# A change to a kernel

A Trainium2 kernel in raw Bass. Each change is traced through the code before it is run; then its result is given, and at the end why.

## The inputs

From the reference program:

~~~python
D_MODEL = 1024
BATCH = 1
SEQ = 256
DEPTH = 2
CHUNK = 64
Q_BLOCK = 128
HEAD_DIM = 64
EPS = 1e-6
NEG_INF = -1e30
A_HEADS = 8
A_KV_HEADS = 2
A_GROUP = A_HEADS // A_KV_HEADS
A_WINDOW = 128
A_WIN_CHUNKS = A_WINDOW // CHUNK
B_HEADS = 8
IDX_HEADS = 8
IDX_DIM = 32
TOPK_MAX = 256
C_HEADS = 8
C_Q_LORA = 384
C_KV_LORA = 256
C_NOPE = 64
C_ROPE = 32
C_V = 64
ROPE_BASE = 10000.0
NUM_BUCKETS = 32
MAX_DISTANCE = 128
N_BRANCH = 3
BRANCH_W = A_HEADS * HEAD_DIM
XA_HEADS = 4
XA_HEAD_DIM = D_MODEL // XA_HEADS
N_MEM = 256
D_FF = 3584
N_EXPERTS = 8
TOP_K_EXPERTS = 2
IN_SPLITS = (A_HEADS * HEAD_DIM, A_KV_HEADS * HEAD_DIM, A_KV_HEADS * HEAD_DIM,
             B_HEADS * HEAD_DIM, HEAD_DIM, HEAD_DIM,
             IDX_HEADS * IDX_DIM, IDX_DIM, IDX_HEADS,
             C_Q_LORA, C_KV_LORA, C_ROPE,
             N_BRANCH * D_MODEL)
IN_COLS = sum(IN_SPLITS)
kernel_name = "chunk_causal_hybrid_gated_mixers_moe"
~~~

The reference program's inputs, by name, type and shape:

~~~text
x: float32 [1, 256, 1024]
mem: float32 [1, 256, 1024]
rel_bias: float32 [32, 16]
norm_mix: float32 [2, 1024]
w_in: float32 [2, 1024, 5448]
sinks: float32 [2, 8]
mla_q_norm: float32 [2, 384]
mla_kv_norm: float32 [2, 256]
mla_w_uq: float32 [2, 384, 768]
mla_w_ukv: float32 [2, 256, 1024]
w_branch: float32 [2, 3, 512, 1024]
w_out: float32 [2, 1024, 1024]
norm_xa: float32 [2, 1024]
norm_mem: float32 [2, 1024]
xa_wq: float32 [2, 1024, 1024]
xa_wkv: float32 [2, 1024, 2048]
xa_wo: float32 [2, 1024, 1024]
norm_ffn: float32 [2, 1024]
ffn_w_gu: float32 [1, 1024, 7168]
ffn_w_down: float32 [1, 3584, 1024]
moe_w_router: float32 [1, 1024, 8]
moe_b_router: float32 [1, 8]
moe_w_gu: float32 [1, 8, 1024, 7168]
moe_w_down: float32 [1, 8, 3584, 1024]
final_norm: float32 [1024]
~~~

## The kernel

This version passes the check below. Parts that the changes do not touch are left out, as marked.

~~~python
from contextlib import ExitStack, contextmanager
import numpy as np
import concourse.bass as bass
from concourse import mybir
F32 = mybir.dt.float32
F32R = mybir.dt.float32r
I32 = mybir.dt.int32
ALU = mybir.AluOpType
ACT = mybir.ActivationFunctionType
AX = mybir.AxisListType
P = 128
S = 256
NT = S // P
D = 1024
KD = D // P
# ... lines 16 to 18 left out
TAKEN = -3e38
# ... lines 20 to 26 left out
F = 3584
E = 8
# ... lines 29 to 40 left out
C_IDENT, C_IOTA, C_TRI, C_ONES = 0, 128, 256, 384
C_COS, C_SIN, N_CONST = 512, 544, 576
# ... lines 43 to 66 left out
class Tally:
    def __init__(self, nc, ctx, known):
        self.nc, self.ctx, self.known = nc, ctx, known
        self.total, self.steps, self.per_trip = {}, {}, {}
# ... lines 71 to 76 left out
        self.total[s] = 0
        self.names[s] = name
        return s
    def mark(self, sem, *step, by=1):
        self.total[sem] += by
        self.last = (self.names[sem], self.total[sem], self.loop)
        if step:
            self.steps[step] = self.last
        return by
# ... lines 86 to 96 left out
    def at(self, *step):
        if self.known is None:
            return 1
        name, value, loop = self.known[0][step]
        if loop is None or loop != self.loop:
            return value
        return (self.pair if name in self.by_pair else self.i) * self.known[1][(loop, name)] + value
    @contextmanager
    def perhaps(self):
        after = dict(self.total)
        yield
        self.total = after
# ... lines 109 to 120 left out
    def trips(self, eng, loop, n):
        before = dict(self.total)
# ... lines 123 to 127 left out
        for sem in self.total:
# ... lines 129 to 133 left out
    def pairs(self, eng, loop, n):
        before = dict(self.total)
# ... lines 136 to 141 left out
        for sem in self.total:
# ... lines 143 to 166 left out
    def product(l, name, source, rows, col, cols, step=512):
# ... lines 168 to 203 left out
def mixer_stream(gu, down):
    out = []
    def columns(name, col, width, first):
# ... lines 207 to 219 left out
def trunk(nc, a, out, consts, onehot, known):
    with ExitStack() as ctx:
        tally = Tally(nc, ctx, known)
        mark, same, now, at, previous, final = tally.mark, tally.same, tally.now, tally.at, tally.previous, tally.final
# ... lines 224 to 226 left out
        def place(name, shape, dt=F32, offset=None):
            size = int(np.prod(shape[1:])) * 4
            if offset is None:
                offset = room[0]
                room[0] += (size + 31) // 32 * 32
            return nc.alloc_sbuf_tensor_at(name, shape, dt, offset=offset)
        whi = place("whi", [P, PIECE_SLOTS, PIECE], F32R)
        wlo = place("wlo", [P, PIECE_SLOTS, PIECE], F32R)
        hT_hi = place("hT_hi", [P, KD, S], F32R)
        hT_lo = place("hT_lo", [P, KD, S], F32R)
        region = room[0]
# ... lines 238 to 244 left out
        cst = place("cst", [P, N_CONST])
        lora_gain = place("lora_gain", [P, C_QL + C_KVL])
        gain_cols = place("gain_cols", [P, 4, KD])
# ... lines 248 to 253 left out
        K1 = 1024
# ... lines 255 to 283 left out
        gain = [place(f"gain{i}", [P, D], offset=region + 64 * K1 + 512 + 4 * K1 * i) for i in range(2)]
# ... lines 285 to 305 left out
        h_hi = [place(f"h_hi{t}", [P, D], F32R, offset=region + (23, 60)[t] * K1) for t in range(NT)]
        h_lo = place("h_lo", [P, NT, D], F32R, offset=region + 8 * K1)
# ... lines 308 to 313 left out
        hidTw_hi = place("hidTw_hi", [P, 12, P], F32R, offset=region + 44 * K1)
        hidTw_lo = place("hidTw_lo", [P, 12, P], F32R, offset=region + 50 * K1)
# ... lines 316 to 325 stand in the diff
        chosen = place("chosen", [P, 3, NT, 2 * E], offset=region + 30 * K1 + 192)
        terms = place("terms", [P, 6, NT, E], offset=region + 30 * K1 + 576)
# ... lines 328 to 332 left out
        sem = tally.semaphore
        raw_loaded = [sem(f"raw{i}_loaded") for i in range(RAW_SLOTS)]
        gain_loaded = [sem(f"gain{i}_loaded") for i in range(2)]
        bank_full = [sem(f"bank{b}_full") for b in range(8)]
        act_freed = [sem(f"bank{b}_freed_by_act") for b in range(8)]
        dve_freed = [sem(f"bank{b}_freed_by_dve") for b in range(8)]
# ... lines 339 to 341 left out
        choice_ready = sem("choice_ready")
        consts_loaded = sem("consts_loaded")
        columns_loaded = sem("columns_loaded")
# ... lines 345 to 353 left out
        gather_full = sem("gather_full")
# ... lines 355 to 357 left out
        high_copied = sem("high_copied")
# ... lines 359 to 374 left out
        norm_ready = sem("norm_ready")
# ... lines 376 to 380 left out
        probs_by_dve = sem("probs_by_dve")
        relu_ready = sem("relu_ready")
# ... lines 383 to 388 stand in the diff
        table_loaded = sem("table_loaded")
        top_ready = sem("top_ready")
        vector_step = sem("vector_step")
# ... lines 392 to 402 left out
        bank = [ctx.enter_context(nc.psum_tensor(f"bank{b}", [P, 512], F32)) for b in range(8)]
        ident = cst[:, C_IDENT:C_IDENT + P]
        def heads(ap, n):
            return ap.rearrange("p (h k) -> p h k", h=n)
        def load_unit(sp, n, src, size, l_base=None, m=None, stored=None):
# ... lines 408 to 424 left out
        class Splitter:
            def __init__(self, eng, high):
                self.eng, self.high, self.next = eng, high, 0
            def one(self, p, unit, off, size, next_trip=False):
                slot, ps = unit % RAW_SLOTS, p % PIECE_SLOTS
                src = raw[:, slot, off:off + size]
# ... lines 431 to 463 left out
        def lin_bank(l, name, b, t):
            return 2 * (blocks[(l, name, b)].number % 2) + t
# ... lines 466 to 468 left out
        MIX = {"A": 0, "B": 1, "C": 2, "X": 3}
# ... lines 470 to 477 left out
        def rstd(l, name, t):
            c, n = cols(l, name)
            return stats[:, c + 2 * n + t:c + 2 * n + t + 1]
# ... lines 481 to 523 left out
        def fill(pe, b, reader):
            if tally.total[b, "act"]:
                pe.wait_ge(act_freed[b], now(act_freed[b], tally.total[b, "act"]))
            if tally.total[b, "dve"]:
                pe.wait_ge(dve_freed[b], now(dve_freed[b], tally.total[b, "dve"]))
            tally.total[b, reader] += 1
# ... lines 530 to 539 left out
        def dense_pe(pe, turn_rest, turn_next):
# ... lines 541 to 572 left out
            def columns(p, b0, i, half=None):
# ... lines 574 to 652 left out
                    dve.scalar_tensor_tensor(hid[:, t], bank[2 + t][:, :], rstd(0, "ffn", t), sil[:, t], ALU.mult, ALU.mult).then_inc(
                        dve_freed[2 + t], mark(dve_freed[2 + t], g, "act", t))
# ... lines 655 to 670 left out
        def dense_out(dve, c):
            dve.wait_ge(piece_used, at("dense", "out", c))
            cs = slice(512 * c, 512 * c + 512)
            for t in range(NT):
                b = 4 + 2 * t + c
                dve.tensor_tensor(x[:, t, cs], bank[b][:, :], x[:, t, cs], ALU.add).then_inc(
# ... lines 677 to 679 left out
        def keep_busy(pe, b, n):
            if tally.total[b, "act"]:
                pe.wait_ge(act_freed[b], now(act_freed[b], tally.total[b, "act"]))
            if tally.total[b, "dve"]:
                pe.wait_ge(dve_freed[b], now(dve_freed[b], tally.total[b, "dve"]))
            for i in range(n):
                pe.transpose(bank[b][:, i % 4 * P:(i % 4 + 1) * P], ident, ident)
# ... lines 687 to 709 stand in the diff
            pe.matmul(bank[b][:, :], scatter[:, t], y_hi[:, 512 * nb:512 * nb + 512], start=True, stop=False)
            pe.matmul(bank[b][:, :], scatter[:, t], y_lo[:, 512 * nb:512 * nb + 512], start=False,
# ... lines 712 to 716 left out
        def empty_products(pe, g):
            fill(pe, 4, "act")
# ... lines 719 to 723 left out
        def mixer_pe(pe, g):
# ... lines 725 to 728 left out
            def trip(key, expert, p1, last_trip):
                q = [0]
                def gathered(sem, step, n_):
                    pe.wait_ge(sem, expert * 2 + at(g, step, "first", n_))
                def piece(acts, parts, ends, gathered_rows=None):
# ... lines 734 to 738 left out
                    hi, lo = acts
# ... lines 740 to 759 left out
                def columns(name, j):
# ... lines 761 to 831 left out
        def mixer_act(act, sp_, g):
# ... lines 833 to 916 left out
            if rnd == 0:
                for t in range(NT):
                    act.wait_ge(norm_ready, at("h_lo", t))
                    act.activation(h[:, t, :], h[:, t, :], ACT.Copy, scale=rstd(l, "ffn", t)).then_inc(
# ... lines 921 to 925 left out
        def mixer_dve(dve, sp_, g, meanwhile=lambda: None, later=lambda: None):
            l, u0, p0, trips, rnd = MIXERS[g]
            def find_places(which, expert):
# ... lines 929 to 936 stand in the diff
            def last_y():
                for nb in range(2):
                    dve.wait_ge(y_high, at(g, "y high", nb))
                    cs = slice(512 * nb, 512 * nb + 512)
                    dve.tensor_tensor(y_lo[:, cs], bank[4 + nb][:, :], y_hi[:, cs].bitcast(F32), ALU.subtract).then_inc(
                        dve_freed[4 + nb], mark(dve_freed[4 + nb], g, "y", nb))
            def add_row(i, t):
# ... lines 944 to 948 left out
                dve.scalar_tensor_tensor(x[:, t, :], rows[:, t, i, :], row_gate[:, i, t:t + 1], x[:, t, :], ALU.mult,
                                         ALU.add).then_inc(vector_step, mark(vector_step, g, "row added", i, t))
# ... lines 951 to 958 left out
            def trip(key, p1, u1, last_trip):
# ... lines 960 to 1009 left out
                else:
                    low_gathered(key, "next")
                    pieces(7)
                    pieces(3)
            if g == "experts2":
                nothing_yet(dve, g)
            find_places("first", 0)
# ... lines 1017 to 1024 stand in the diff
            trip(LAST[g], p0 + PIECES * (E - 1), u0 + UNITS * (E - 1), True)
            last_y()
            for t in range(NT):
                add_back(t)
# ... lines 1029 to 1042 stand in the diff
            for t in range(NT):
                dve.max(rt[:, 8, t], rt[:, 0, t]).then_inc(vector_step, mark(vector_step))
            dve.wait_ge(vector_step, tally.total[vector_step])
            dve.tensor_scalar(rs[:, 4:6].unsqueeze(2), rt[:, 8, :, 0:1], -1.0, None, ALU.mult).then_inc(
                top_ready, mark(top_ready, "top"))
            step(dve.memset(rt[:, 8, :, 2:8], -TAKEN))
# ... lines 1049 to 1068 stand in the diff
            for rnd in range(2):
                dve.tensor_tensor(tab[:, rnd, 0:E, 2:4].rearrange("p e t -> p t e"), rt[:, 7], gates_of, ALU.mult).then_inc(
                    vector_step, mark(vector_step, "table", 0))
        def split_h(dve, t):
            dve.wait_ge(high_copied, at("h_hi", t))
# ... lines 1074 to 1081 stand in the diff
        block = ctx.enter_context(nc.Block())
        @block.sync
        def _(sp):
            n = 0
            def straight(l):
                nonlocal n
                while units[n] is not None:
                    src, k0, ku, col, width = units[n]
                    view = src.rearrange("(k p) n -> p k n", p=P)[:, k0:k0 + ku, col:col + width]
# ... lines 1091 to 1098 left out
                    if n == 3:
                        sp.dma_start(x[:, :, :], a["x"].rearrange("b (t p) d -> p (b t) d", p=P)).then_inc(
                            x_loaded, mark(x_loaded, "x_in", by=16))
                        sp.dma_start(cst[:, C_IDENT + P:], consts[:, C_IDENT + P:]).then_inc(
# ... lines 1103 to 1106 left out
            def dense_gu(j, n, base=None, m0=0, halves=(0, 1, 0, 1), sides=(0, 0, 1, 1)):
                view = a["ffn_w_gu"].rearrange("e (k p) n -> p (e k) n", p=P)
                for m in range(4):
                    src = view[:, 4 * halves[m]:4 * halves[m] + 4, bass.ds(512 * j + F * sides[m], 512)]
# ... lines 1111 to 1122 left out
            def experts(g):
# ... lines 1124 to 1153 left out
        def _(pool):
# ... lines 1155 to 1186 left out
            def rope(l):
# ... lines 1188 to 1190 left out
                def turn(x1, x2, c, s_, tmp, key):
                    for n, (o, x_, y_) in enumerate(((tmp[0], x1, c), (tmp[1], x2, s_), (tmp[2], x1, s_), (tmp[3], x2, c))):
                        pool.tensor_tensor(o, x_, y_, ALU.mult).then_inc(rope_step, mark(rope_step, l, key, n))
                        pool.wait_ge(rope_step, at(l, key, n))
                    pool.tensor_tensor(x1, tmp[0], tmp[1], ALU.subtract).then_inc(rope_step, mark(rope_step, l, key, 4))
                    pool.wait_ge(rope_step, at(l, key, 4))
                    pool.tensor_tensor(x2, tmp[2], tmp[3], ALU.add).then_inc(rope_step, mark(rope_step, l, key, "done"))
                    pool.wait_ge(rope_step, at(l, key, "done"))
# ... lines 1199 to 1215 left out
            for l in range(DEPTH):
# ... lines 1217 to 1233 left out
                if l == 0:
                    power((l, "mem"), cols(l, "mem"))
                    for t in range(NT):
                        pool.dma_start(mem_rstd.ap()[t * P:(t + 1) * P, :], rstd(0, "mem", t)).then_inc(
# ... lines 1238 to 1241 left out
                pool.wait_ge(merged_ready, at("merge", l, "YC", 1, 1))
                load_gain(0, (l, "xa", "gain"), a["norm_xa"][l])
                pool.wait_ge(mem_scale_stored, at("mem rstd"))
                pool.dma_start(mem_scale[:, :], mem_rstd.ap().rearrange("m one -> (m one)").partition_broadcast(P)).then_inc(
                    mem_scale_loaded, mark(mem_scale_loaded, l, "mem scale", by=16))
                power((l, "xa"), cols(l, "xa"))
                pool.wait_ge(norm_ready, at(l, "xa", "h", 1))
                load_gain(0, (l, "ffn", "gain"), a["norm_ffn"][l])
                if l:
                    pool.wait_ge(bank_full[7], at(l, "X", "S", 1, 7))
                    pool.dma_start(r_raw[:, :, :], a["moe_w_router"][0].rearrange("(k p) e -> p k e", p=P)).then_inc(
                        router_loaded, mark(router_loaded, "r_w", by=16))
                    pool.dma_start(r_bias[:, :], a["moe_b_router"][0].partition_broadcast(P)).then_inc(
# ... lines 1255 to 1262 stand in the diff
                def step(ins, *key):
                    ins.then_inc(row_step, mark(row_step, *key))
                    pool.wait_ge(row_step, tally.total[row_step])
                pool.wait_ge(vector_step, at("table", rnd))
                pool.wait_ge(consts_loaded, at("consts"))
# ... lines 1268 to 1270 left out
                inside, count, first = (chosen[:, i, :, E:2 * E] for i in range(3))
                def before(i, d):
# ... lines 1273 to 1327 left out
        def _(act):
# ... lines 1329 to 1342 left out
            def transposed_high(key, hi, kt0, t, b, kts=4):
                act.wait_ge(bank_full[b], at(*key))
                act.activation(hi[:, kt0:kt0 + kts, t * P:(t + 1) * P], heads(bank[b][:, 0:kts * P], kts), ACT.Copy).then_inc(
                    high_copied, mark(high_copied, "hi", *key))
            def to_high(l, name, hi, halves=(0, 1)):
                for q in halves:
                    for t in range(NT):
                        transposed_high((l, name, t, q), hi, 4 * q, t, 4 + 2 * t + q)
# ... lines 1351 to 1358 left out
            def softmax(l, m, t, n_heads, nk, buf, extra=None, name=None, b0=0):
                st = sstats[:, MIX[m], t]
# ... lines 1361 to 1369 left out
            def normalise(l, m, t, buf):
                st = sstats[:, MIX[m], t]
# ... lines 1372 to 1411 left out
            for l in range(DEPTH):
# ... lines 1413 to 1540 left out
                for t in range(NT):
                    act.wait_ge(dve_freed[lin_bank(l, "WO", 1, t)], at("merge", l, "WO", 1, t))
# ... lines 1543 to 1552 left out
                evac(l, "XQ", 1, 0, lambda bb: [(qXT[:, 4:6, :], heads(bb[:, :], 2), 1.0)])
                sp_.upto(l, "XV", 0, 1)
                sp_.upto(l, "XV", 0, 3)
                softmax(l, "X", 0, X_H, MEM, smX[:, 0])
                sp_.upto(l, "XV", 1, 0)
                evac(l, "XV", 0, 0, lambda bb: [(vX[:, 0, 0:512], bb[:, 0:512], rstd(0, "mem", 0))])
                softmax(l, "X", 1, X_H, MEM, smX[:, 1])
                sp_.upto(l, "XV", 1, 2)
                take_out(l, ("X", "pT", 0), xprob_jobs(0))
# ... lines 1562 to 1569 stand in the diff
                evac(l, "XV", 1, 0, lambda bb: [(vX[:, 0, 512:1024], bb[:, 0:512], rstd(0, "mem", 0))])
                for t in range(NT):
                    transposed_high((l, "X", "pv", t, 1), hT_hi, 4, t, XPV[t][1])
                sp_.upto(l, "XO", 1, 0)
                if tally.total[squares_ready]:
                    act.wait_ge(squares_ready, tally.total[squares_ready])
                for t in range(NT):
                    act.wait_ge(dve_freed[lin_bank(l, "XO", 0, t)], at("merge", l, "XO", 0, t))
                    half_square(l, 0, t)
                sp_.through(l, "XO", 1)
                if not l:
# ... lines 1581 to 1602 stand in the diff
                        act.activation(rt[:, 6, t], rt[:, 0, t], ACT.Exp, bias=rs[:, 4 + t:5 + t]).then_inc(
                            exp_ready, mark(exp_ready, "rexp", t))
                    act.activation(stats[:, 94:95], stats[:, 95:96], ACT.Silu).then_inc(exp_ready, mark(exp_ready, "silu's table"))
                    mixer_act(act, sp_, "experts")
# ... lines 1607 to 1625 left out
        def _(pe):
# ... lines 1627 to 1666 left out
            def linear_turned(l, name, b, hi, lo, *turned, first=0, last=None):
                blk = blocks[(l, name, b)]
                banks = [lin_bank(l, name, b, u) for u in range(2)]
# ... lines 1670 to 1702 left out
            def turn(jobs, b, by, *key):
                fill(pe, b, by)
                for src, rows, col in jobs:
                    ins = pe.transpose(bank[b][0:rows, col:col + P], src, ident)
                ins.then_inc(bank_full[b], mark(bank_full[b], *key))
            def turn_all(l, name, src, sem, step, halves=(0, 1)):
                for q in halves:
                    for t in range(NT):
                        pe.wait_ge(sem, at(*step(q, t)))
                        turn([(src[:, t, (4 * q + i) * P:(4 * q + i + 1) * P], P, i * P) for i in range(4)],
                             4 + 2 * t + q, "dve", l, name, t, q)
# ... lines 1714 to 1759 left out
            for l in range(DEPTH):
# ... lines 1761 to 1916 left out
                def weigh_x(t, q):
                    if q == 0:
                        for i in range(2):
                            pe.wait_ge(freed[i % 2][4 + 2 * t + i], at(l, ("X", "pT", t), i, "out"))
                    for u in range(NT):
                        pe.wait_ge(freed[u][lin_bank(l, "XV", q, u)], at("evac", l, "XV", q, u))
# ... lines 1923 to 1929 left out
                    ins.then_inc(bank_full[b], mark(bank_full[b], l, "X", "pv", t, q))
# ... lines 1931 to 1937 left out
                linear(l, "XO", 0, hT_hi, hT_lo, "X", "pv", last=1)
                weigh_x(0, 1)
# ... lines 1940 to 1981 stand in the diff
                             lambda: turn_all(1, "T1", h, norm_ready, lambda q, t: (1, "mix", "h", q, t), (0,)))
            pe.wait_ge(more_known, at("more"))
# ... lines 1984 to 1988 left out
        def _(dve):
            sp_ = Splitter(dve, False)
            def norm_ms(l, name):
# ... lines 1992 to 1995 left out
                if name == "lora":
                    v = stats[:, c0:c0 + 4].rearrange("p (t q) -> p q t", q=2)
                    o = stats[:, c0 + 4:c0 + 8].rearrange("p (t q) -> p q t", q=2)
                    dve.tensor_scalar(o[:, 0], v[:, 0], 1.0 / C_QL, EPS, ALU.mult, ALU.add).then_inc(vector_step, mark(vector_step))
                    dve.wait_ge(vector_step, tally.total[vector_step])
                    dve.tensor_scalar(o[:, 1], v[:, 1], 1.0 / C_KVL, EPS, ALU.mult, ALU.add).then_inc(
# ... lines 2002 to 2014 left out
            def times_gain(l, name, q, t):
                cs = slice(512 * q, 512 * q + 512)
                if name == "XO":
                    dve.wait_ge(dve_freed[lin_bank(l, "XO", q, t)], at("merge", l, "XO", q, t))
                dve.tensor_tensor(h[:, t, cs], x[:, t, cs], gain[0][:, cs], ALU.mult).then_inc(
                    norm_ready, mark(norm_ready, l, "ffn" if name == "XO" else name, "h", q, t))
            def transposed_low(key, hi, lo, kt0, t, b, kts=4):
                dve.wait_ge(high_copied, at("hi", *key))
                ts = slice(t * P, (t + 1) * P)
                dve.tensor_tensor(lo[:, kt0:kt0 + kts, ts], heads(bank[b][:, 0:kts * P], kts),
                                             hi[:, kt0:kt0 + kts, ts].bitcast(F32), ALU.subtract).then_inc(
                                                 dve_freed[b], mark(dve_freed[b], "lo", *key))
            def to_low(l, name, hi, lo, halves=(0, 1)):
                for q in halves:
                    for t in range(NT):
                        transposed_low((l, name, t, q), hi, lo, 4 * q, t, 4 + 2 * t + q)
# ... lines 2031 to 2041 left out
            def scaled_scores(l, m, t, heads_of, buf, bias, scale):
                nk = NK[t]
                for b, hs in heads_of:
# ... lines 2045 to 2051 left out
                    src = heads(bank[b][:, 0:n * nk], n)
# ... lines 2053 to 2059 left out
            def masked_max(l, m, t, n_heads, nk, buf, sink=False):
                st = sstats[:, MIX[m], t]
# ... lines 2062 to 2072 left out
            def inverse(l, m, t, n_heads, sink=False):
                st = sstats[:, MIX[m], t]
# ... lines 2075 to 2111 left out
            def merge(l, name, b, t, first):
# ... lines 2113 to 2125 left out
            def add_to_x(l, name, b, t):
                bk = lin_bank(l, name, b, t)
                dve.wait_ge(summed(l, name, b, t), at("lin", l, name, b, t))
                cs = slice(512 * b, 512 * b + 512)
                if name == "WO":
                    ins = dve.scalar_tensor_tensor(x[:, t, cs], bank[bk][:, 0:512], 0.5, x[:, t, cs], ALU.mult, ALU.add)
                else:
                    ins = dve.tensor_tensor(x[:, t, cs], bank[bk][:, 0:512], x[:, t, cs], ALU.add)
                ins.then_inc(dve_freed[bk], mark(dve_freed[bk], "merge", l, name, b, t))
            def index_scores(l, t):
                nk = NK[t]
                sc = score[:, t, 0:nk]
                for n_, hh in enumerate([r + 4 * g for r in range(4) for g in range(2)]):
# ... lines 2139 to 2141 left out
                    src = bank[4 + r][:, g * nk:(g + 1) * nk]
# ... lines 2143 to 2165 left out
            for l in range(DEPTH):
# ... lines 2167 to 2349 left out
                for t in range(NT):
                    for half in range(2):
                        b = 4 + 2 * t + half
                        dve.wait_ge(bank_full[b], at(l, "X", "S", t, b))
                        dve.scalar_tensor_tensor(smX[:, t, 2 * half:2 * half + 2, :], heads(bank[b][:, :], 2), X_D ** -0.5,
                                                 mem_scale[:, :].unsqueeze(1).to_broadcast([P, 2, MEM]), ALU.mult, ALU.mult).then_inc(dve_freed[b], mark(dve_freed[b], l, "X", "scaled", t, b))
                    dve.wait_ge(dve_freed[b], at(l, "X", "scaled", t, b))
                    masked_max(l, "X", t, X_H, MEM, smX[:, t])
                    sp_.upto(l, "XV", 0, 3 + t)
                evac(l, "XV", 0, 1, lambda bb: [(vX[:, 1, 0:512], bb[:, 0:512], rstd(0, "mem", 1))])
                for t in range(NT):
                    inverse(l, "X", t, X_H)
                    sp_.upto(l, "XV", 1, 1 + t)
# ... lines 2363 to 2375 stand in the diff
                sp_.upto(l, "XO", 1, 0)
                dve.wait_ge(gain_loaded[0], at(l, "ffn", "gain"))
                for t in range(NT):
                    add_to_x(l, "XO", 0, t)
                for t in range(NT):
                    times_gain(l, "XO", 0, t)
                sp_.through(l, "XO", 1)
                if not l:
# ... lines 2384 to 2393 stand in the diff
                        dve.wait_ge(squares_ready, at(l, "ffn", "half", q, t))
                c = HALF_SQ + 4 * l
                dve.tensor_tensor(stats[:, c0:c0 + 2], stats[:, c:c + 2], stats[:, c + 2:c + 4], ALU.add).then_inc(
                    vector_step, mark(vector_step))
                dve.wait_ge(vector_step, tally.total[vector_step])
                dve.tensor_scalar(stats[:, c0 + 2:c0 + 4], stats[:, c0:c0 + 2], 1.0 / D, EPS, ALU.mult, ALU.add).then_inc(
# ... lines 2400 to 2412 stand in the diff
                    dve.wait_ge(gain_loaded[0], at(1, "mix", "gain"))
                    for t in range(NT):
                        times_gain(1, "mix", 0, t)
                sp_.next = segments[l][1] + PIECES * segments[l][2]
            def final_norm(g):
                c = FIN_COLS[g]
                for t in range(NT):
                    dve.wait_ge(squares_ready, at(g, "fin", "ssq", 1, t))
                    dve.tensor_tensor(stats[:, c + t:c + t + 1], half_sq(0, 0, t), half_sq(0, 1, t), ALU.add).then_inc(
                        vector_step, mark(vector_step))
                    dve.wait_ge(vector_step, tally.total[vector_step])
                    dve.tensor_scalar(stats[:, c + 2 + t:c + 3 + t], stats[:, c + t:c + t + 1], 1.0 / D, EPS, ALU.mult,
                                      ALU.add).then_inc(mean_ready, mark(mean_ready, g, "fin", "ms", t))
                dve.wait_ge(gain_loaded[0], at("fin", "gain"))
                for t in range(NT):
                    dve.wait_ge(rstd_ready, at(g, "fin", "rstd", t))
# ... lines 2429 to 2442 left out
def build(fresh, shapes):
    known = None
    for _ in range(2):
# ... lines 2446 to 2448 left out
        consts = nc.dram_tensor("in_consts", [P, N_CONST], F32, kind="ExternalInput").ap()
        onehot = nc.dram_tensor("in_onehot", [BUCKETS, 384], F32, kind="ExternalInput").ap()
        out = nc.dram_tensor("out", [1, S, D], F32, kind="ExternalOutput").ap()
        tally = trunk(nc, a, out, consts, onehot, known)
# ... lines 2453 to 2466 left out
~~~

## The check

Each version is built for the chip and then run in the instruction-level simulator with its race detector on. The run must end, and the outputs must be finite and agree with the reference within bounds. A version can fail by a data race, a semaphore race, a deadlock, NaN or inf, wrong values, a read of memory that it has not written, or a refusal by the build. The simulator fills memory that was never written with NaN and refuses most reads of bytes that still belong to an earlier tile. The race detector takes semaphore waits and drains, with what follows from them, as order. Queue order serves between TensorE's matmuls and transposes, except in the row-tile case below; on another engine it does not order a compute instruction's write after an earlier compute instruction's read, whatever the distance. It also counts as data races, when nothing orders them, two engines on one PSUM bank and 32-partition quadrant, reads included; two matmuls from different row tiles of one tiling mode into one bank and quadrant; and two Pool instructions in which different Q7 cores both read or both write the same 16 partitions, the cores being counted from each operand's start partition. A wait on an engine's compute instruction covers its earlier compute instructions. Most reads of SBUF or PSUM bytes last written under another tensor's name are refused, padding included.

## Change 1, to the kernel above

~~~diff
--- before.py
+++ after.py
@@ -316,10 +316,11 @@
         tab = place("tab", [P, 2, E + 2, 4], offset=region + 27 * K1)
         rt = place("rt", [P, 12, NT, E], offset=region + 28 * K1)
         r_raw = place("r_raw", [P, KD, E], offset=region + 29 * K1)
-        r_hi = place("r_hi", [P, KD, E], F32R, offset=region + 29 * K1 + 256)
-        r_lo = place("r_lo", [P, KD, E], F32R, offset=region + 29 * K1 + 512)
+        r_both = place("r_both", [P, KD, 2 * E], F32R, offset=region + 29 * K1 + 256)
+        r_hi, r_lo = r_both[:, :, 0:E], r_both[:, :, E:2 * E]
+        chosen_two = place("chosen_two", [P, NT, E], F32R, offset=region + 30 * K1 + 64)
         r_bias = place("r_bias", [P, E], offset=region + 29 * K1 + 768)
-        logits_T = place("logits_T", [E, S], offset=region + 35 * K1)
+        before_ones = place("before_ones", [P, 2 * P], F32R, offset=region + 35 * K1)
         rs = place("rs", [P, 16], offset=region + 30 * K1)
         y_sb = place("y_sb", [P, D], offset=region + 19 * K1)
         rows = place("rows", [P, NT, 2, D], offset=biasA_at)
@@ -383,6 +384,10 @@
         rope_step = sem("rope_step")
         router_loaded = sem("router_loaded")
         router_low = sem("router_low")
+        router_scaled = sem("router_scaled")
+        before_ready = sem("before_ready")
+        turned_high = sem("turned_high")
+        late_h = sem("late_h")
         rstd_ready = sem("rstd_ready")
         sinks_loaded = sem("sinks_loaded")
         squares_ready = sem("squares_ready")
@@ -687,23 +692,25 @@
         ROWS = (2, 3)
         def gather_first(pe, g):
             pe.wait_ge(expert_step, at(g, "pick", "first"))
-            for n_, b in enumerate(ROWS):
+            for b in ROWS:
                 if tally.total[b, "act"]:
                     pe.wait_ge(act_freed[b], now(act_freed[b], tally.total[b, "act"]))
                 if tally.total[b, "dve"]:
                     pe.wait_ge(dve_freed[b], now(dve_freed[b], tally.total[b, "dve"]))
-                for low in range(2):
-                    for t in range(NT):
-                        if low:
-                            pe.wait_ge(norm_ready, at("h_lo", t))
-                        else:
-                            pe.wait_ge(high_copied, at("h_hi", t))
+            for low in range(2):
+                for t in range(NT):
+                    if low:
+                        pe.wait_ge(norm_ready, at("h_lo", t))
+                    else:
+                        pe.wait_ge(high_copied, at("h_hi", t))
+                    src = h_lo[:, t] if low else h_hi[t]
+                    for n_, b in enumerate(ROWS):
                         for i in range(4):
                             k = 4 * n_ + i
-                            src = h_lo[:, t] if low else h_hi[t]
                             ins = pe.matmul(bank[b][:, i * P:(i + 1) * P], src[:, k * P:(k + 1) * P], pick[:, t, :],
                                             start=not low and t == 0 and i == 0, stop=bool(low) and t == NT - 1 and i == 3)
-                ins.then_inc(gather_full, mark(gather_full, g, "gather", "first", n_))
+                        if low and t == NT - 1:
+                            ins.then_inc(gather_full, mark(gather_full, g, "gather", "first", n_))
         def back_product(pe, g, t, nb):
             b = back_bank(t, nb)
             fill(pe, b, "dve")
@@ -929,8 +936,9 @@
                 for t in range(NT):
                     dve.tensor_scalar(pick[:, t, :], cst[:, C_IOTA:C_IOTA + P], tab[:, rnd, expert, t:t + 1], None,
                                       ALU.is_equal).then_inc(expert_step, mark(expert_step, g, "pick", which))
-            def low_gathered(key, which):
-                for n_, b in enumerate(ROWS):
+            def low_gathered(key, which, banks=(0, 1)):
+                for n_ in banks:
+                    b = ROWS[n_]
                     dve.wait_ge(gather_high, at(key, "hi", which, n_))
                     dve.tensor_tensor(xg_lo[:, 4 * n_:4 * n_ + 4], heads(bank[b][:, :], 4), xg_hi[:, 4 * n_:4 * n_ + 4].bitcast(F32),
                                       ALU.subtract).then_inc(gather_low, mark(gather_low, key, "lo", which, n_))
@@ -1017,8 +1025,8 @@
             meanwhile()
             for q in range(3):
                 sp_.one(p0 + q, u0 + q // 2, PIECE * (q % 2), PIECE)
-                if q == 0:
-                    low_gathered(g, "first")
+                if q < 2:
+                    low_gathered(g, "first", (q,))
             later()
             with tally.trips(dve, g, E - 1):
                 trip(g, p0, u0, False)
@@ -1029,14 +1037,15 @@
         def nothing_yet(dve, g):
             dve.memset(scatter[:, :, :].bitcast(F32), 0.0).then_inc(expert_step, mark(expert_step, g, "nothing"))
         def route(dve):
-            nothing_yet(dve, "experts")
-            dve.wait_ge(bank_full[7], at("logits_turned"))
             dve.wait_ge(router_loaded, at("r_b"))
             for t in range(NT):
-                dve.scalar_tensor_tensor(rt[:, 0, t], bank[7][:, t * E:(t + 1) * E], rstd(1, "ffn", t), r_bias[:, :],
-                                         ALU.mult, ALU.add).then_inc(*((dve_freed[7], mark(dve_freed[7], "logits")) if t else
-                                                                       (vector_step, mark(vector_step))))
-            dve.wait_ge(dve_freed[7], at("logits"))
+                dve.wait_ge(bank_full[t], at("router", t))
+                dve.scalar_tensor_tensor(rt[:, 1, t], bank[t][:, 0:E], rstd(1, "ffn", t), r_bias[:, :], ALU.mult,
+                                         ALU.add).then_inc(vector_step, mark(vector_step))
+                dve.wait_ge(vector_step, tally.total[vector_step])
+                dve.scalar_tensor_tensor(rt[:, 0, t], bank[t][:, E:2 * E], rstd(1, "ffn", t), rt[:, 1, t], ALU.mult,
+                                         ALU.add).then_inc(dve_freed[t], mark(dve_freed[t], "logits", t))
+                dve.wait_ge(dve_freed[t], at("logits", t))
             def step(ins):
                 ins.then_inc(vector_step, mark(vector_step))
                 dve.wait_ge(vector_step, tally.total[vector_step])
@@ -1049,20 +1058,19 @@
             for t in range(NT):
                 dve.match_replace(rt[:, 1, t], rt[:, 8, t], rt[:, 0, t], TAKEN).then_inc(vector_step, mark(vector_step))
             dve.wait_ge(vector_step, tally.total[vector_step])
-            dve.tensor_scalar(rt[:, 5], rt[:, 1], 0.5 * TAKEN, None, ALU.is_lt).then_inc(choice_ready, mark(choice_ready, "chosen"))
+            dve.tensor_scalar(chosen_two[:, :, :], rt[:, 1], 0.5 * TAKEN, None, ALU.is_lt).then_inc(choice_ready, mark(choice_ready, "chosen"))
             dve.wait_ge(choice_ready, at("chosen"))
-            step(dve.tensor_scalar(rt[:, 9], rt[:, 5], -4096.0, 4096.0, ALU.mult, ALU.add))
-            split_h(dve, 1)
+            step(dve.tensor_scalar(rt[:, 9], chosen_two[:, :, :].bitcast(F32), -4096.0, 4096.0, ALU.mult, ALU.add))
             dve.wait_ge(bank_full[6], at("places"))
             dve.tensor_tensor(tab[:, 0, 0:E, 0:2].rearrange("p e t -> p t e"), bank[6][:, 0:16].rearrange("p (t e) -> p t e", t=NT),
-                              rt[:, 9], ALU.add).then_inc(vector_step, mark(vector_step, "place table"))
-            dve.wait_ge(vector_step, at("place table"))
+                              rt[:, 9], ALU.add).then_inc(dve_freed[6], mark(dve_freed[6], "place table"))
+            dve.wait_ge(dve_freed[6], at("place table"))
         def route_gates(dve):
             def step(ins):
                 ins.then_inc(vector_step, mark(vector_step))
                 dve.wait_ge(vector_step, tally.total[vector_step])
             dve.wait_ge(exp_ready, at("rexp", 1))
-            step(dve.tensor_tensor(rt[:, 7], rt[:, 6], rt[:, 5], ALU.mult))
+            step(dve.tensor_tensor(rt[:, 7], rt[:, 6], chosen_two[:, :, :].bitcast(F32), ALU.mult))
             step(dve.tensor_reduce(rs[:, 6:8], rt[:, 7], AX.X, ALU.add))
             step(dve.reciprocal(rs[:, 8:10], rs[:, 6:8]))
             gates_of = rs[:, 8:10].unsqueeze(2).to_broadcast([P, NT, E])
@@ -1074,8 +1082,9 @@
             dve.scalar_tensor_tensor(h_lo[:, t, :], h[:, t, :], rstd(1, "ffn", t), h_hi[t][:, :].bitcast(F32), ALU.mult,
                                      ALU.subtract).then_inc(norm_ready, mark(norm_ready, "h_lo", t))
         def route_again(dve):
-            dve.tensor_reduce(rs[:, 10:11], bank[6][:, 16:24], AX.X, ALU.max).then_inc(dve_freed[6], mark(dve_freed[6], "ranks"))
-            dve.wait_ge(dve_freed[6], at("ranks"))
+            dve.wait_ge(bank_full[7], at("ranks"))
+            dve.tensor_reduce(rs[:, 10:11], bank[7][:, 0:E], AX.X, ALU.max).then_inc(dve_freed[7], mark(dve_freed[7], "ranks"))
+            dve.wait_ge(dve_freed[7], at("ranks"))
             dve.tensor_scalar(more[:, :], rs[:, 10:11], P + 0.5, None, ALU.is_gt).then_inc(more_known, mark(more_known, "more"))
             dve.tensor_scalar(tab[:, 1, 0:E, 0:2], tab[:, 0, 0:E, 0:2], -float(P), None, ALU.add).then_inc(vector_step, mark(vector_step, "table", 1))
             dve.wait_ge(vector_step, at("table", 1))
@@ -1255,8 +1264,15 @@
                         router_loaded, mark(router_loaded, "r_b", by=16))
                 for t in range(NT):
                     normalise(l, "X", t, X_H, smX[:, t])
+                if l:
+                    pool.wait_ge(gain_loaded[0], at(l, "ffn", "gain"))
+                    for t in range(NT):
+                        pool.wait_ge(dve_freed[lin_bank(l, "XO", 1, t)], at("merge", l, "XO", 1, t))
+                        pool.tensor_tensor(h[:, t, 512:], x[:, t, 512:], gain[0][:, 512:], ALU.mult).then_inc(
+                            late_h, mark(late_h, l, "ffn", "late h", t))
                 power((l, "ffn"), cols(l, "ffn"))
-            pool.wait_ge(norm_ready, at(1, "ffn", "h", 1, 1))
+            pool.wait_ge(norm_ready, at(1, "ffn", "h", 0, 1))
+            pool.wait_ge(late_h, at(1, "ffn", "late h", 1))
             load_gain(0, ("fin", "gain"), a["final_norm"])
             def find_rows(g):
                 rnd = MIXERS[g][4]
@@ -1562,8 +1578,8 @@
                 sp_.upto(l, "XV", 1, 3)
                 take_out(l, ("X", "pT", 1), xprob_jobs(1))
                 if l:
-                    act.wait_ge(router_loaded, at("r_b"))
-                    act.activation(r_hi[:, :, :], r_raw[:, :, :], ACT.Copy).then_inc(high_copied, mark(high_copied, "r_hi"))
+                    act.wait_ge(router_scaled, at("r_w by gain"))
+                    act.activation(r_hi, r_raw[:, :, :], ACT.Copy).then_inc(high_copied, mark(high_copied, "r_hi"))
                 transposed_high((l, "X", "pv", 0, 0), hT_hi, 0, 0, XPV[0][0])
                 sp_.upto(l, "XO", 0, 0)
                 transposed_high((l, "X", "pv", 1, 0), hT_hi, 0, 1, XPV[1][0])
@@ -1581,22 +1597,27 @@
                     sp_.dense(P0, 2)
                 act.wait_ge(piece_used, at("used", blocks[(l, "XO", 1)].piece0 + 1))
                 to_high(l, "T3", hT_hi, (0,))
+                if l:
+                    act.wait_ge(consts_loaded, at("consts"))
+                    act.activation(before_ones[:, :], cst[:, C_TRI:C_TRI + 2 * P], ACT.Copy).then_inc(
+                        before_ready, mark(before_ready, "before and ones"))
                 act.wait_ge(piece_used, at("lin", l, "XO", 1, 1))
                 for t in range(NT):
                     act.wait_ge(dve_freed[lin_bank(l, "XO", 1, t)], at("merge", l, "XO", 1, t))
                     half_square(l, 1, t)
                 if not l:
                     sp_.dense(P0 + 2, 2)
-                to_high(l, "T3", hT_hi, (1,))
+                    to_high(l, "T3", hT_hi, (1,))
+                else:
+                    transposed_high((l, "T3", 1, 1), hT_hi, 4, 1, 7)
                 if l:
                     def high_of_h(t):
+                        act.wait_ge(norm_ready, at(l, "ffn", "h", 0, t))
+                        act.wait_ge(late_h, at(l, "ffn", "late h", t))
                         act.activation(h_hi[t][:, :], h[:, t, :], ACT.Copy, scale=rstd(l, "ffn", t)).then_inc(
                             high_copied, mark(high_copied, "h_hi", t))
                     act.wait_ge(rstd_ready, at(l, "ffn", "rstd"))
                     high_of_h(0)
-                    act.wait_ge(bank_full[0], at("router"))
-                    act.activation(logits_T[:, :], bank[0][0:E, 0:S], ACT.Copy).then_inc(
-                        act_freed[0], mark(act_freed[0], "logits_out"))
                     high_of_h(1)
                     act.wait_ge(top_ready, at("top"))
                     for t in range(NT):
@@ -1940,42 +1961,56 @@
                 weigh_x(1, 1)
                 linear(l, "XO", 0, hT_hi, hT_lo, "X", "pv", first=1)
                 linear(l, "XO", 1, hT_hi, hT_lo, last=2)
-                turn_all(l, "T3", h, norm_ready, lambda q, t: (l, "ffn", "h", q, t), (0,))
+                def turn_x(q, t):
+                    pe.wait_ge(dve_freed[lin_bank(l, "XO", q, t)], at("merge", l, "XO", q, t))
+                    turn([(x[:, t, (4 * q + i) * P:(4 * q + i + 1) * P], P, i * P) for i in range(4)], 4 + 2 * t + q, "dve", l, "T3", t, q)
+                if l:
+                    for t in range(NT):
+                        turn_x(0, t)
+                else:
+                    turn_all(l, "T3", h, norm_ready, lambda q, t: (l, "ffn", "h", q, t), (0,))
                 linear(l, "XO", 1, hT_hi, hT_lo, first=2)
                 if l:
-                    def router(hi, lo, k, st, en):
-                        return pe.matmul(bank[0][0:E, 0:S], hi[:, k], lo[:, k], start=st, stop=en)
+                    def router(t, q, of):
+                        for k in range(4 * q, 4 * q + 4):
+                            ins = pe.matmul(bank[t][:, 0:2 * E], of[:, k, t * P:(t + 1) * P], r_both[:, k, :],
+                                            start=of is hT_hi and k == 0, stop=of is hT_lo and k == KD - 1)
+                        return ins
                     pe.wait_ge(router_low, at("r_lo"))
-                    fill(pe, 0, "act")
-                    for q in range(2):
-                        if q:
-                            turn_all(l, "T3", h, norm_ready, lambda q, t: (l, "ffn", "h", q, t), (1,))
-                        for t in range(NT):
-                            pe.wait_ge(high_copied, at("hi", l, "T3", t, q))
-                        for k in range(4 * q, 4 * q + 4):
-                            router(r_hi, hT_hi, k, k == 0, False)
-                            router(r_lo, hT_hi, k, False, False)
-                        for t in range(NT):
-                            pe.wait_ge(dve_freed[4 + 2 * t + q], at("lo", l, "T3", t, q))
-                        for k in range(4 * q, 4 * q + 4):
-                            ins = router(r_hi, hT_lo, k, False, k == KD - 1)
-                    ins.then_inc(bank_full[0], mark(bank_full[0], "router"))
-                    pe.wait_ge(act_freed[0], at("logits_out"))
-                    fill(pe, 7, "dve")
-                    for t in range(NT):
-                        ins = pe.transpose(bank[7][:, t * E:(t + 1) * E], logits_T[:, t * P:(t + 1) * P], ident[0:E, 0:E])
-                    ins.then_inc(bank_full[7], mark(bank_full[7], "logits_turned"))
+                    fill(pe, 0, "dve")
+                    pe.wait_ge(high_copied, at("hi", l, "T3", 0, 0))
+                    router(0, 0, hT_hi)
+                    pe.wait_ge(dve_freed[4], at("lo", l, "T3", 0, 0))
+                    router(0, 0, hT_lo)
+                    turn_x(1, 0)
+                    fill(pe, 1, "dve")
+                    pe.wait_ge(high_copied, at("hi", l, "T3", 1, 0))
+                    router(1, 0, hT_hi)
+                    turn_x(1, 1)
+                    pe.wait_ge(dve_freed[6], at("lo", l, "T3", 1, 0))
+                    router(1, 0, hT_lo)
+                    pe.wait_ge(turned_high, at("hi", l, "T3", 0, 1))
+                    router(0, 1, hT_hi)
+                    pe.wait_ge(dve_freed[5], at("lo", l, "T3", 0, 1))
+                    router(0, 1, hT_lo).then_inc(bank_full[0], mark(bank_full[0], "router", 0))
+                    pe.wait_ge(high_copied, at("hi", l, "T3", 1, 1))
+                    router(1, 1, hT_hi)
+                    pe.wait_ge(dve_freed[7], at("lo", l, "T3", 1, 1))
+                    router(1, 1, hT_lo).then_inc(bank_full[1], mark(bank_full[1], "router", 1))
                     empty_products(pe, "experts")
-                    keep_busy(pe, 1, 8)
+                    keep_busy(pe, 3, 10)
+                    pe.wait_ge(before_ready, at("before and ones"))
                     pe.wait_ge(choice_ready, at("chosen"))
                     fill(pe, 6, "dve")
-                    tri, ones = cst[:, C_TRI:C_TRI + P], cst[:, C_ONES:C_ONES + P]
-                    pe.matmul(bank[6][:, 0:8], tri, rt[:, 5, 0], start=True, stop=True)
-                    pe.matmul(bank[6][:, 8:16], ones, rt[:, 5, 0], start=True, stop=False)
-                    pe.matmul(bank[6][:, 8:16], tri, rt[:, 5, 1], start=False, stop=True)
-                    pe.matmul(bank[6][:, 16:24], ones, rt[:, 5, 0], start=True, stop=False)
-                    pe.matmul(bank[6][:, 16:24], ones, rt[:, 5, 1], start=False, stop=True).then_inc(
+                    earlier, ones = before_ones[:, 0:P], before_ones[:, P:2 * P]
+                    pe.matmul(bank[6][:, 0:2 * E], earlier, chosen_two[:, :, :], start=True, stop=False)
+                    pe.matmul(bank[6][:, E:2 * E], ones, chosen_two[:, 0], start=False, stop=True).then_inc(
                         bank_full[6], mark(bank_full[6], "places"))
+                    fill(pe, 7, "dve")
+                    pe.matmul(bank[7][:, 0:E], ones, chosen_two[:, 0], start=True, stop=False)
+                    pe.matmul(bank[7][:, 0:E], ones, chosen_two[:, 1], start=False, stop=True).then_inc(
+                        bank_full[7], mark(bank_full[7], "ranks"))
+                    keep_busy(pe, 3, 5)
                     mixer_pe(pe, "experts")
                 else:
                     dense_pe(pe, lambda: turn_all(0, "T3", h, norm_ready, lambda q, t: (0, "ffn", "h", q, t), (1,)),
@@ -2363,13 +2398,18 @@
                 take_out(l, ("X", "pT", 0), xprob_jobs(0))
                 sp_.upto(l, "XV", 1, 3)
                 take_out(l, ("X", "pT", 1), xprob_jobs(1))
+                if l:
+                    dve.wait_ge(router_loaded, at("r_b"))
+                    dve.wait_ge(columns_loaded, at("gain columns"))
+                    dve.tensor_tensor(r_raw[:, :, :], r_raw[:, :, :], gain_cols[:, 3, :].unsqueeze(2).to_broadcast([P, KD, E]),
+                                      ALU.mult).then_inc(router_scaled, mark(router_scaled, "r_w by gain"))
                 transposed_low((l, "X", "pv", 0, 0), hT_hi, hT_lo, 0, 0, XPV[0][0])
                 sp_.upto(l, "XO", 0, 0)
                 transposed_low((l, "X", "pv", 1, 0), hT_hi, hT_lo, 0, 1, XPV[1][0])
                 evac(l, "XV", 1, 1, lambda bb: [(vX[:, 1, 512:1024], bb[:, 0:512], rstd(0, "mem", 1))])
                 if l:
                     dve.wait_ge(high_copied, at("r_hi"))
-                    dve.tensor_tensor(r_lo[:, :, :], r_raw[:, :, :], r_hi[:, :, :].bitcast(F32), ALU.subtract).then_inc(
+                    dve.tensor_tensor(r_lo, r_raw[:, :, :], r_hi.bitcast(F32), ALU.subtract).then_inc(
                         router_low, mark(router_low, "r_lo"))
                 for t in range(NT):
                     transposed_low((l, "X", "pv", t, 1), hT_hi, hT_lo, 4, t, XPV[t][1])
@@ -2384,10 +2424,20 @@
                     sp_.dense(P0, 2)
                     dve.memset(hidT_hi[:, 0, 0].bitcast(F32), 0.0).then_inc(expert_step, mark(expert_step, "dense", "zero"))
                 to_low(l, "T3", hT_hi, hT_lo, (0,))
-                add_to_x(l, "XO", 1, 0)
-                times_gain(l, "XO", 1, 0)
-                add_to_x(l, "XO", 1, 1)
-                times_gain(l, "XO", 1, 1)
+                if l:
+                    nothing_yet(dve, "experts")
+                    add_to_x(l, "XO", 1, 0)
+                    add_to_x(l, "XO", 1, 1)
+                    dve.wait_ge(bank_full[5], at(l, "T3", 0, 1))
+                    dve.tensor_copy(hT_hi[:, 4:8, 0:P], heads(bank[5][:, :], 4)).then_inc(
+                        turned_high, mark(turned_high, "hi", l, "T3", 0, 1))
+                    dve.wait_ge(turned_high, at("hi", l, "T3", 0, 1))
+                    dve.tensor_tensor(hT_lo[:, 4:8, 0:P], heads(bank[5][:, :], 4), hT_hi[:, 4:8, 0:P].bitcast(F32),
+                                      ALU.subtract).then_inc(dve_freed[5], mark(dve_freed[5], "lo", l, "T3", 0, 1))
+                else:
+                    for t in range(NT):
+                        add_to_x(l, "XO", 1, t)
+                        times_gain(l, "XO", 1, t)
                 c0, _ = cols(l, "ffn")
                 for q in range(2):
                     for t in range(NT):
@@ -2400,13 +2450,18 @@
                     mean_ready, mark(mean_ready, l, "ffn", "ms"))
                 if not l:
                     sp_.dense(P0 + 2, 2)
-                to_low(l, "T3", hT_hi, hT_lo, (1,))
+                    to_low(l, "T3", hT_hi, hT_lo, (1,))
                 if l:
+                    transposed_low((l, "T3", 1, 1), hT_hi, hT_lo, 4, 1, 7)
                     dve.wait_ge(rstd_ready, at(l, "ffn", "rstd"))
-                    split_h(dve, 0)
-                if l:
                     route(dve)
-                    mixer_dve(dve, sp_, "experts", lambda: route_gates(dve), lambda: route_again(dve))
+                    def split_rows():
+                        for t in range(NT):
+                            split_h(dve, t)
+                    def gates_and_ranks():
+                        route_gates(dve)
+                        route_again(dve)
+                    mixer_dve(dve, sp_, "experts", split_rows, gates_and_ranks)
                 else:
                     dense_dve(dve, sp_)
                     dense_out(dve, 0)
~~~

### Trace

1. Hunks in order.
 - Placement: `r_both` (512 B at 29K+256, with `r_hi`/`r_lo` as slices), `chosen_two` (64 B at 30K+64), `before_ones` (1024 B at 35K) replacing `logits_T`.
 - Four new semaphores.
 - `gather_first`: loop order becomes low, t, bank, i.
 - `low_gathered`: a `banks` argument; called per q.
 - `route`: reads banks 0 and 1, no longer the transposed bank 7; `chosen_two` replaces `rt[:,5]`; bank 6 is freed at "place table".
 - `route_again`: reads bank 7.
 - Pool: writes the second half of `h`; gain wait altered.
 - ACT: `r_hi` after scaling, `before_ones`, T3's second half only for (1,1), `high_of_h` waits, logits copy removed.
 - PE: transposes `x`; router with tokens on partitions; places in bank 6, ranks in bank 7.
 - DVE: scales `r_raw`, copies bank 5 to `hT_hi`, moves `nothing_yet`, `split_h` and the gates.

2. Placement. `r_both` is 8·16·4 = 512 B, 29K+256 to 29K+768, where `r_bias` starts. `rs` is 64 B and ends at 30K+64; `chosen_two` ends at 30K+128, before `chosen` at 30K+192. `before_ones` fills the 1024 B that `logits_T` held. Lines 328 to 332 and the attention-phase tensors are left out, so other tenants of these bytes cannot be listed.

3. Is `before_ones` written too early for a tenant of 35K? ACT writes it after `to_high(l, "T3", hT_hi, (0,))`, which waits for T3 transposes queued behind `linear(l, "XO", 0...)` and `weigh_x(1, 1)`. The printed X-phase PE reads precede that. What `half_square` uses as scratch afterwards is left out.

4. Router arithmetic. `hT` now holds transposed `x`, and DVE multiplies `r_raw` by `gain_cols[:, 3, :]` with index (p, k), matching the "(k p) e -> p k e" load. Then rstd·Σ x·g·w + b equals the old logits. Is row 3 the ffn gain of layer 1? The load of `gain_cols` is left out and the diff does not touch it. This stays open.

5. Router accumulation, t=0: hi k=0..3 with start at k=0; lo 0..3; hi 4..7; lo 4..7 with stop at k=7. The output is `bank[0][:, 0:16]`, 128 tokens by 16. Columns 0:8 sum x·r_hi, 8:16 sum x·r_lo. DVE forms rstd·first + bias in `rt[:,1,t]`, waits, then adds rstd·second. That is complete. Bank 1 likewise, its start separate from bank 0's. One PSUM input per instruction, so the Trainium skill's VectorE limit in its PSUM page is met.

6. Bank counts. `fill(pe, 0, "dve")` and `fill(pe, 1, "dve")` each add one; `route` increments `dve_freed[t]` once per t, the first read going to `vector_step`. Bank 6: places fill, one free at "place table". Bank 7: T3 (1,1) fill and "lo"; ranks fill and "ranks". Bank 5: fill in `turn_x(1, 0)`, one "lo". Each fill has exactly one free.

7. Does T3 read `x` safely? `turn_x(q,t)` waits for `dve_freed` at ("merge", l, "XO", q, t), the very instruction that writes `x[:, t, cs]`. The next printed writer is `add_row`, behind the experts' results.

8. `hT_hi[:, 4:8, 0:P]` is now written by DVE. Could PE still read the XO operand there? DVE waits `bank_full[5]` at (l,"T3",0,1), and that transpose is issued after `linear(l, "XO", 1, ..., first=2)`; a wait on an engine's compute instruction covers its earlier compute instructions. The copy is followed by a `turned_high` wait before the subtraction reads it. PE waits `turned_high`, then `dve_freed[5]`. ACT no longer touches bank 5 for T3 (0,1), so there is no bank collision between ACT and DVE there. For (1,1), ACT has already waited on XO's last piece and then on `bank_full[7]`.

9. Cycle around T3? PE needs bank 4's "lo", then merge XO 1,0 for `turn_x(1,0)`. DVE: `to_low` q=0, memset, both `add_to_x` (needing only XO 1's linear, already issued), then bank 5. PE reaches `turn_x(1,1)` needing merge 1,1, done before DVE's bank 5 wait. ACT: both T3 q=0 copies, `before_ones`, half squares, bank 7. No wait points back.

10. `h`. DVE writes columns 0:512, Pool 512:1024 after `gain_loaded[0]` and the merge; Pool reads SBUF only. `high_of_h(t)` waits both `norm_ready` (0,t) and `late_h` t. DVE's `split_h` waits `high_copied`, so Pool's half reaches it through ACT. The fin gain load waits norm_ready (0,1), covering DVE's reads of `gain[0]`, and late_h 1, covering Pool's. Pool's late writes precede `power`, whose mean needs ACT squares that do not wait for Pool's late rows; no cycle. Both Pool operands cover all partitions from the same start, so the core ownership agrees.

11. `r_raw` scaled in place: the wait at "r_b" is the total of both router DMAs. ACT waits `router_scaled`; `r_lo` waits `high_copied`; PE waits `router_low`, which covers both halves of `r_both`.

12. Places. `earlier` times [chosen0, chosen1] fills 0:16 with start; `ones` times chosen0 adds to 8:16. Result: tri·c0 and tri·c1 + ones·c0, as before. The start bit clears the bank once, and the second matmul finds its bits set. Bank 7 gets ones·c0 + ones·c1, the old 16:24. `C_TRI:C_TRI+256` is tri then ones. The 0/1 values survive F32R, and F32R meets F32R. The moving operand is [P,2,8] against a [P,16] output: sixteen columns each; how the builder compares the shapes is not printed.

13. Gather reordering. Bank 2 and bank 3 each see start once at low=0, t=0, i=0; later i find cleared bits and overwrite. The `then_inc` sits after the i loop, on t=1 low=1, once per bank. `keep_busy(pe, 3, ...)` waits for bank 3's readers and precedes the gather in PE order; its transposes leave bits that the start clears.

14. The order of DVE work in the experts: `find_places`, `split_h` 0 and 1, piece 0, `low_gathered` 0, piece 1, `low_gathered` 1, piece 2, gates and ranks. PE's gather needs pick and h_lo; both come first. ACT reaches `mixer_act` after the exps, which need `top_ready` from `route`. Could PE block on bank 7 before "ranks"? DVE's printed waits before `later` are on gather results and, in `split_h`, on ACT's `h_hi` copies; bank 6 was held to the same point in the old code, and the printed dependency runs forward. Pool's `table` waits are met in `later`.

15. `nothing_yet` now precedes `add_to_x(l, "XO", 1, 0)`. `scatter`'s address is left out; the memset still follows T3's first-half copies, hence the X-phase PE work. `expert_step` only rises earlier.

16. `rt[:,1,t]` reuse: written, waited, read into `rt[:,0,t]`, waited through `dve_freed[t]`, then overwritten by `match_replace`. `rt[:,5]` has no remaining printed reader.

17. Weighing. No printed line gives a race, a cycle or a wrong sum. The riskiest new access is DVE's write of `hT_hi[:, 4:8, 0:P]`, closed by `dve.wait_ge(bank_full[5], at(l, "T3", 0, 1))`. Residual doubt lies in row 3 of `gain_cols` (wrong values) and in unseen tenants of 35K, 30K+64 and `scatter`. The forecast is that the version passes.

Verdict before the run: it passes the check (chance of passing: 77 in 100).

### Result

The version deadlocked.

~~~text
DeadlockException: Deadlock detected!
simulate(): machine quiescent with 13 timeline(s) still parked — deadlock:
  Core 0: DVE waits for PE, PE waits for DVE.
  The program has branches, so an instruction said to be still to come may never run.
  Core 0: DVE is stuck at I-15284 (TensorReduce, kernel.py:1086): bank7_full (Sem115) is 38 and must be >= 39. PE I-10315 (Matmult, kernel.py:797) would add 1, but comes 162 instructions after I-10073, where PE is stuck; 13 more instructions would add to it.
  Core 0: PE is stuck at I-10073 (Matmult, kernel.py:763): low_ready (Sem155) is 289 and must be >= 290. DVE I-15299 (TensorTensor, kernel.py:446) would add 1, but comes 6 instructions after I-15284, where DVE is stuck; 332 more instructions would add to it.
  Core 0: PL is stuck at I-1604 (RegisterMove, just before kernel.py
~~~

## Trying a fix

DVE stops at its wait before the TensorReduce of `route_again`: bank7_full is 38 and must be 39. PE is past the ranks matmuls already, inside `mixer_pe` at I-10073, wanting low_ready 290 from DVE I-15299, behind that wait. So 39 is a wrong threshold. `mark` stores `self.steps[step] = self.last` under the step alone, without the semaphore. Change 1 gives `bank_full[7]` the step "ranks" on PE and then, in the DVE block recorded later, gives `dve_freed[7]` the same step. The second entry replaces the first, and `at("ranks")` returns the freed count for both waits. The repair can give the two events separate steps. Renaming the DVE one and its own wait is enough; the PE mark stays. "places" and "place table", "router" and "logits", and the printed "hi" and "lo" T3 keys do not collide. The PL line is cut.

~~~diff
--- before.py
+++ after.py
@@ -1084,6 +1084,6 @@
         def route_again(dve):
             dve.wait_ge(bank_full[7], at("ranks"))
-            dve.tensor_reduce(rs[:, 10:11], bank[7][:, 0:E], AX.X, ALU.max).then_inc(dve_freed[7], mark(dve_freed[7], "ranks"))
-            dve.wait_ge(dve_freed[7], at("ranks"))
+            dve.tensor_reduce(rs[:, 10:11], bank[7][:, 0:E], AX.X, ALU.max).then_inc(dve_freed[7], mark(dve_freed[7], "ranks read"))
+            dve.wait_ge(dve_freed[7], at("ranks read"))
             dve.tensor_scalar(more[:, :], rs[:, 10:11], P + 0.5, None, ALU.is_gt).then_inc(more_known, mark(more_known, "more"))
             dve.tensor_scalar(tab[:, 1, 0:E, 0:2], tab[:, 0, 0:E, 0:2], -float(P), None, ALU.add).then_inc(vector_step, mark(vector_step, "table", 1))
~~~

`at("ranks")` now gives PE's own count of `bank_full[7]`, reached before `mixer_pe`, and the new step gives the freed count. DVE can go on to the pieces that raise low_ready. No semaphore, increment or byte is added. What remains is what the stop hid: the expert phase after `later`, the unseen tenants near 35K and 30K+64, and whether row 3 of `gain_cols` holds the right gain. These weigh less than the evidence for the name clash. Chance of passing: 86 in 100.

The patched version passed the check.

The run confirms that separating the two steps ends the deadlock and that no further fault stops the check; the patched version was not run on a chip. The patch cures the fault: DVE's wait now asks for the count of its own semaphore. It adds no order and gives up nothing of the change. Renaming the PE mark and the `bank_full[7]` wait instead would serve equally.

## Why change 1 failed

The rule comes from `mark` and `at`: a step name holds one entry, the last one marked, and `at` returns its value without asking which semaphore the caller waits on. Before the change, "ranks" was marked on `dve_freed[6]` alone, so nothing collided.

A chip would hang too (not run): the threshold is built into the program, and the Trainium skill's page on debugging hangs lists unsatisfiable semaphore waits as a cause.

The trace in hindsight. Step 14 is where it went wrong. It asked "Could PE block on bank 7 before "ranks"?" and concluded that "the printed dependency runs forward". It took `at("ranks")` to yield the PE mark's value, and never opened `mark` and `at`, whose printed lines settle the question. Its last claim, that Pool's `table` waits "are met in `later`", holds in the failing version only for `table` 0, which `route_gates` marks first; DVE stops in `route_again` before the instruction that marks `table` 1.

Step 6 counted one free for each fill, which is sound for the readers of banks 6 and 7, but it never resolved the thresholds of the waits. Step 1 noted only that `route_again` reads bank 7, without the repeated key. Step 17's statement that no printed line gives a cycle is false. The doubts it left open, on `gain_cols` row 3 and unseen tenants, are not this failure; the patched version keeps those lines and passes.

To carry over. When a change adds a mark to a ledger keyed by step name alone, search for that name in every other mark and resolve each `at` to the last mark traced. A second use replaces the first entry, and a wait meant for the first then silently takes the second's count, even when that count belongs to another semaphore.
